# A change to a kernel

A Trainium2 kernel in Tile for eight cores. Each change is traced through the code before it is run; then its result is given, and at the end why.

## The inputs

From the reference program:

~~~python
D_MODEL = 1024
BATCH = 1
SEQ = 512
DEPTH = 1
RMS_EPS = 1e-5
HG_EXPAND = 128
HG_HEADS = D_MODEL // HG_EXPAND
HG_DK = HG_EXPAND
HG_DV = D_MODEL // HG_HEADS
HG_FDIM = HG_HEADS * HG_DK
HG_VW = HG_HEADS * HG_DV
HG_CHUNK = 64
SWA_HEADS = 16
SWA_KV_HEADS = 4
SWA_GROUP = SWA_HEADS // SWA_KV_HEADS
SWA_HEAD_DIM = 64
SWA_QW = SWA_HEADS * SWA_HEAD_DIM
SWA_KW = SWA_KV_HEADS * SWA_HEAD_DIM
SWA_WINDOW = 128
SWA_BLOCK = 128
T5_BUCKETS = 32
T5_MAX_EXACT = 16
T5_MAX_DIST = 128
MEM_LEN = 256
XA_HEADS = 4
XA_HEAD_DIM = D_MODEL // XA_HEADS
N_EXPERTS = 32
TOP_K = 4
D_FF = D_MODEL
SWIGLU_ALPHA = 1.702
SWIGLU_LIMIT = 7.0
MOE_BLOCK = 128
IN_WIDTHS = (HG_FDIM, HG_FDIM, HG_VW, HG_VW, SWA_QW, SWA_KW, SWA_KW, D_MODEL, D_MODEL)
IN_COLS = sum(IN_WIDTHS)
kernel_name = 'hybrid_hgrn2_swa_sink_moe_block'
_drawn_inputs = setup_float32
def setup_float32(seed: int = 0) -> dict:
    key = jax.random.key(0)
    ks = jax.random.split(key, 26)
    L, D, E = DEPTH, D_MODEL, N_EXPERTS
    def nrm(k, shape, scale):
        return scale * jax.random.normal(k, shape, jnp.float32)
    return {
        'x': nrm(ks[0], (BATCH, SEQ, D), 1.0),
        'mem': nrm(ks[1], (BATCH, MEM_LEN, D), 1.0),
        't5_table': nrm(ks[2], (T5_BUCKETS, SWA_HEADS), 0.5),
        'lb_logits': nrm(ks[3], (DEPTH + 1, HG_FDIM), 0.5),
        'norm_mix': 1.0 + nrm(ks[4], (L, D), 0.1),
        'w_in': nrm(ks[5], (L, D, IN_COLS), D ** -0.5),
        'b_gates': nrm(ks[6], (L, 2, D), 0.1),
        'hg_norm_gain': 1.0 + nrm(ks[7], (L, HG_DV), 0.1),
        'swa_sinks': nrm(ks[8], (L, SWA_HEADS), 0.5),
        'w_branch_a': nrm(ks[9], (L, HG_VW, D), HG_VW ** -0.5),
        'w_branch_b': nrm(ks[10], (L, SWA_QW, D), SWA_QW ** -0.5),
        'w_mix_out': nrm(ks[11], (L, D, D), D ** -0.5),
        'norm_xa': 1.0 + nrm(ks[12], (L, D), 0.1),
        'xa_w_q': nrm(ks[13], (L, D, XA_HEADS * XA_HEAD_DIM), D ** -0.5),
        'xa_w_k': nrm(ks[14], (L, D, XA_HEADS * XA_HEAD_DIM), D ** -0.5),
        'xa_w_v': nrm(ks[15], (L, D, XA_HEADS * XA_HEAD_DIM), D ** -0.5),
        'xa_w_o': nrm(ks[16], (L, XA_HEADS * XA_HEAD_DIM, D), (XA_HEADS * XA_HEAD_DIM) ** -0.5),
        'norm_ffn': 1.0 + nrm(ks[17], (L, D), 0.1),
        'w_router': nrm(ks[18], (L, D, E), D ** -0.5),
        'b_router': nrm(ks[19], (L, E), 0.01),
        'w_gate_up': nrm(ks[20], (L, E, D, 2 * D_FF), D ** -0.5),
        'b_gate_up': nrm(ks[21], (L, E, 2 * D_FF), 0.02),
        'w_down': nrm(ks[22], (L, E, D_FF, D), D_FF ** -0.5),
        'b_down': nrm(ks[23], (L, E, D), 0.02),
        'norm_final': 1.0 + nrm(ks[24], (D,), 0.1),
    }
def setup_float32(seed=0):
    import zlib
    import numpy as np
    out = dict(_drawn_inputs(seed))
    spreads = {}
    factors = {'swa_sinks': 4.0, 'b_gate_up': 5.343, 'b_down': 6.09}
    for name, (base, spread) in spreads.items():
        noise = np.random.default_rng([zlib.crc32(name.encode()), seed]).standard_normal(out[name].shape)
        drawn = base * np.exp(spread * noise) if base else spread * noise
        out[name] = jnp.asarray(drawn.astype(out[name].dtype))
    for name, factor in factors.items():
        out[name] = (out[name] * factor).astype(out[name].dtype)
    return out
def setup_inputs():
    return {k: jnp.asarray(v).astype(jnp.bfloat16) for k, v in setup_float32(0).items()}
~~~

## The kernel

This version passes the check below. Parts that the changes do not touch are left out, as marked.

~~~python
import math
import ml_dtypes
import numpy as np
import concourse.bass as bass
from concourse import mybir
BF = mybir.dt.bfloat16
F32 = mybir.dt.float32
A = mybir.ActivationFunctionType
O = mybir.AluOpType
X = mybir.AxisListType.X
GR = [list(range(8))]
S8 = ("core_a", "core_b", "hbm")
C = 96
EPS = 1e-5
NEG = -30000.0
def input_shard_spec():
    return {
        "t5_table": (None, S8),
        "lb_logits": (None, S8),
        "b_gates": (None, None, S8),
        "swa_sinks": (None, S8),
        "xa_w_k": (None, None, S8),
# ... lines 23 to 27 left out
    }
def _bucket(n):
    if n < 16:
        return n
    v = np.log(np.float32(n) / np.float32(16)) / np.float32(math.log(8)) * np.float32(16)
    return min(31, 16 + int(v))
def _consts():
    bf = ml_dtypes.bfloat16
    ident = np.eye(128, dtype=np.float32)
# ... lines 37 to 46 left out
        same = ii[:, None] // (2 * b) == ii[None] // (2 * b)
# ... lines 48 to 54 left out
    fold = np.zeros((128, 128), np.float32)
# ... lines 56 to 59 left out
    iota = np.tile(np.arange(1, C + 1, dtype=np.float32)[None], (128, 1))
    return dict(ident=ident.astype(bf), oh=oh.astype(bf), mask=mask.reshape(128, 768).astype(bf),
                u=u.astype(bf), fold=fold, iota=iota.astype(bf))
def kernel(tc, ins, outs):
    nc = tc.nc
    V, SC, PE, GP, SY = nc.vector, nc.scalar, nc.tensor, nc.gpsimd, nc.sync
    pid = nc.partition_id()
    cst = _consts()
    from contextlib import ExitStack
    with ExitStack() as st:
        pp = st.enter_context(tc.sbuf_pool(name="pp", bufs=1))
        wp = st.enter_context(tc.sbuf_pool(name="wp", bufs=1))
        psum = st.enter_context(tc.psum_pool(name="ps", bufs=8))
        def P(shape, dt, name):
            return pp.tile(shape, dt, name=name)
        def W(shape, dt, name, kb):
            return wp.tile(shape, dt, name=name, offset=int(kb * 1024))
        def ps(name, shape=(128, 512), dt=F32):
            return psum.tile(list(shape), dt, name=name, tag="ps")
        last = []
        def act(out, in_, func, **kw):
            r = SC.activation(out, in_, func, **kw)
            if last and last[-1][0]:
                after(r, last[-1][1], False)
            last.append((False, r))
            return r
        def table(name):
            r = SC.preload_act_table_set(name)
            if last:
                after(r, last[-1][1], False)
            last.append((True, r))
        def mm(out, l, r, start=True, stop=True, **kw):
            return PE.matmul(out, l, r, start=start, stop=stop, **kw)
        def after(w, e, sync=True):
            tc.add_manual_dep(w.ins, e.ins.name, mybir.DependencyInfo(mybir.DependencyClass.Sync if sync else mybir.DependencyClass.NoSync, mybir.DependencyReason.DATA),
                              reason="keep the DMA queue clear for the exchange")
        hist = []
        limit = [1600]
        def ld(out, in_, kb, gate=None):
            d = SY.dma_start(out=out, in_=in_)
            if gate is not None:
                after(d, gate)
            tot = kb
            for p_, k_ in reversed(hist):
                tot += k_
                if tot > limit[0]:
                    after(d, p_)
                    break
            hist.append((d, kb))
            return d
        t5s = P([33, 2], BF, "t5s")
        SC.dma_start(out=t5s[0:32, :], in_=ins["t5_table"][:, :])
        ohc = P([33, 384], BF, "ohc")
        SC.dma_start(out=ohc[:], in_=nc.inline_tensor(cst["oh"], name="c_oh")[:])
        table("natural_log_exp_and_others")
        xs = [W([128, 1024], BF, f"x{t}", 2 * t) for t in range(4)]
        for t in range(4):
            ld(xs[t][:], ins["x"][0, t * 128:(t + 1) * 128, :], 256)
        ident = P([128, 128], BF, "ident")
        SC.dma_start(out=ident[:], in_=nc.inline_tensor(cst["ident"], name="c_ident")[:])
        vecs = P([128, 128], BF, "vecs")
        GP.memset(vecs[:], 0.0)
        row = [0]
        off = {}
        def addv(name, ap, n):
            off[name] = row[0]
            GP.dma_start(out=vecs[row[0]:row[0] + n, :], in_=ap)
            row[0] += n
        addv("mix", ins["norm_mix"][0].rearrange("(k p) -> k p", p=128), 8)
        addv("lb", ins["lb_logits"][:, :], 2)
        addv("bg", ins["b_gates"][0], 2)
        addv("hg", ins["hg_norm_gain"][:, :], 1)
        addv("xa", ins["norm_xa"][0].rearrange("(k p) -> k p", p=128), 8)
        addv("ffn", ins["norm_ffn"][0].rearrange("(k p) -> k p", p=128), 8)
        addv("bgu", ins["b_gate_up"][0].rearrange("e (k p) -> (e k) p", p=128), 64)
        BB = P([128, 2, 768], BF, "BB")
        V.memset(t5s[32:33, :], 1.0)
        tb = P([33, 2, 128], BF, "tb")
        V.tensor_copy(tb[:], t5s[:].unsqueeze(2).to_broadcast([33, 2, 128]))
        scr = nc.dram_tensor("t5scr", [2, 128 * 384], BF)
        for i in range(2):
# ... lines 141 to 144 left out
            GP.dma_start(out=scr[i].rearrange("(p j) -> p j", j=384), in_=vb[:])
            src = bass.AP(scr, i * 128 * 384 + 127, [[383, 128], [0, 3], [1, 256]])
            GP.dma_start(out=BB[:, i].rearrange("p (a b) -> p a b", a=3), in_=src)
            GP.memset(BB[:, i, 0:128], NEG)
        win = {}
        wofs = {}
        def load_win(name, c0, w, kb):
            t = W([128, 8, w], BF, "w_" + name, kb)
            win[name] = t
            ld(t[:], ins["w_in"][0, :, bass.ds(c0, w)].rearrange("(k p) c -> p k c", p=128), 256)
        load_win("hf", pid * 128 + 1024, 128, 112)
        load_win("hq", pid * 128, 128, 114)
        wnat = W([128, 8, 192], BF, "w_nat", 116)
        load_win("sq", pid * 128 + 4096, 128, 121)
        wsk = W([128, 8, 128], BF, "w_sk", 119)
        for i in range(2):
            ld(wsk[:, :, 64 * i:64 * i + 64], ins["w_in"][0, :, bass.ds((pid >> 1) * 64 + 5120, 64)].rearrange("(k p) c -> p k c", p=128), 128)
        ld(wnat[:, :, 0:128], ins["w_in"][0, :, bass.ds(pid * 128 + 2048, 128)].rearrange("(k p) c -> p k c", p=128), 256)
        ld(wnat[:, :, 128:192], ins["w_in"][0, :, bass.ds((pid >> 1) * 64 + 5376, 64)].rearrange("(k p) c -> p k c", p=128), 128)
        load_win("hg", pid * 128 + 3072, 128, 123)
        load_win("ga", pid * 128 + 5632, 128, 125)
        load_win("gb", pid * 128 + 6656, 128, 144)
        mem_t = [W([128, 1024], BF, f"mem{t}", 28 + 2 * t) for t in range(2)]
        for t in range(2):
            ld(mem_t[t][:], ins["mem"][0, t * 128:(t + 1) * 128, :], 256)
        wk = W([128, 8, 128], BF, "wk", 32)
        ld(wk[:], ins["xa_w_k"][0].rearrange("(k p) c -> p k c", p=128), 256)
        wv = W([128, 8, 128], BF, "wv", 34)
        ld(wv[:], ins["xa_w_v"][0].rearrange("(k p) c -> p k c", p=128), 256)
        big = {}
        def load_big(name, key, kb, gate=None):
            t = W([128, 8, 1024], BF, name, kb)
            big[name] = t
            for hf in range(4):
                ld(t[:, 2 * hf:2 * hf + 2, :], ins[key][0, 256 * hf:256 * hf + 256, :].rearrange("(k p) c -> p k c", p=128), 512, gate if hf == 0 else None)
        load_big("wa", "w_branch_a", 48)
        load_big("wb", "w_branch_b", 64)
        xf = P([128, 512], BF, "xf")
        for h in range(2):
            ld(xf[64 * h:64 * h + 64, :], ins["x"][0, bass.ds(pid * 64, 64), 512 * h:512 * h + 512], 64)
        iota = P([128, C], BF, "iota")
        SY.dma_start(out=iota[:], in_=nc.inline_tensor(cst["iota"], name="c_iota")[:])
        uc = P([64, 128], BF, "uc")
        SY.dma_start(out=uc[:], in_=nc.inline_tensor(cst["u"], name="c_u")[:])
        foldc = P([128, 128], F32, "foldc")
        SY.dma_start(out=foldc[:], in_=nc.inline_tensor(cst["fold"], name="c_fold")[:])
        brt = P([128, 32], BF, "brt")
        SY.dma_start(out=brt[:], in_=ins["b_router"][0].partition_broadcast(128))
        gfin = P([128, 512], BF, "gfin")
        for h in range(2):
            SY.dma_start(out=gfin[64 * h:64 * h + 64, :], in_=ins["norm_final"][512 * h:512 * h + 512].partition_broadcast(64))
        wr = P([128, 8, 32], BF, "wr")
        SY.dma_start(out=wr[:], in_=ins["w_router"][0].rearrange("(k p) c -> p k c", p=128))
        load_big("wm", "w_mix_out", 80)
        load_big("wq", "xa_w_q", 96)
        ones = P([128, 128], BF, "ones")
        GP.memset(ones[:], 1.0 / 128)
        one1 = P([64, 128], BF, "one1")
        GP.memset(one1[:], 1.0)
        onesf = P([128, 1], F32, "onesf")
        GP.memset(onesf[:], 1.0)
        maskc = W([128, 6, 128], BF, "maskc", 138)
        GP.dma_start(out=maskc[:].rearrange("p l t -> p (l t)"), in_=nc.inline_tensor(cst["mask"], name="c_mask")[:])
        sinks = P([128, 2], BF, "sinks")
        GP.dma_start(out=sinks[:], in_=ins["swa_sinks"][0].partition_broadcast(128))
        qb, kb_ = {}, {}
        for l, b in enumerate((16, 8, 4, 2, 1)):
# ... lines 212 to 219 left out
        V.memset(oneT[:], 1.0)
        def sigm(out, p, sign, e, bias=None):
            kw = {} if bias is None else {"bias": bias}
            act(e, p, A.Exp, scale=-sign, **kw)
            act(e, e, A.Ln, bias=oneT[:])
            act(out, e, A.Exp, scale=-1.0)
        rs = P([128, 4], F32, "rs")
        junk = W([128, 1024], BF, "junk", 24)
        junk2 = W([128, 1024], BF, "junk2", 26)
        hT = W([128, 8, 512], BF, "hT", 16)
        hn_ = [W([128, 1024], BF, f"hn{t}", 8 + 2 * t) for t in range(4)]
        for t in range(4):
            if t % 2 == 0:
                V.scalar_tensor_tensor(junk[:], xs[t][:], 1.0, xs[t][:], O.mult, O.mult, accum_out=ss[:, t:t + 1])
            else:
                act(junk2[:], xs[t][:], A.Square, accum_out=ss[:, t:t + 1])
            act(rs[:, t:t + 1], ss[:, t:t + 1], A.Ln, scale=1.0 / 1024, bias=epsT[:])
            act(rs[:, t:t + 1], rs[:, t:t + 1], A.Exp, scale=-0.5)
            V.tensor_scalar(hn_[t][:], xs[t][:], rs[:, t:t + 1], None, O.mult)
        vps = ps("vps", (128, 128), BF)
        PE.transpose(vps[:], vecs[:], ident[:])
        vT = P([128, 128], F32, "vT")
        V.tensor_copy(vT[:], vps[:])
        mixg = vT[:, off["mix"]:off["mix"] + 8]
        for t in range(4):
# ... lines 245 to 247 left out
            if t != 1:
                V.tensor_tensor(hT[:, :, t * 128:(t + 1) * 128], pt[:], mixg.unsqueeze(2).to_broadcast([128, 8, 128]), O.mult)
            else:
                for k in range(8):
                    act(hT[:, k, t * 128:(t + 1) * 128], pt[:, k, :], A.Copy, scale=vT[:, off["mix"] + k:off["mix"] + k + 1])
        lb = P([128, 3], F32, "lb")
        dl = P([128, 1], F32, "dl")
        V.tensor_tensor(dl[:], vT[:, off["lb"] + 1:off["lb"] + 2], vT[:, off["lb"]:off["lb"] + 1], O.subtract)
        act(dl[:], dl[:], A.Exp)
        V.tensor_scalar(dl[:], dl[:], 1.0, None, O.add)
        V.reciprocal(lb[:, 0:1], dl[:])
        V.tensor_scalar(lb[:, 1:2], lb[:, 0:1], 1.0, None, O.subtract)
        V.tensor_scalar(lb[:, 2:3], lb[:, 1:2], -1.0, None, O.mult)
        nbg = P([128, 2], F32, "nbg")
        V.tensor_scalar(nbg[:], vT[:, off["bg"]:off["bg"] + 2], -1.0, None, O.mult)
        def projT(w, name):
            p = ps("p_" + name)
            for k in range(8):
                mm(p[:], w[:, k, :], hT[:, k, :], start=k == 0, stop=k == 7)
            return p
        pay = W([128, 8, 4, 64], BF, "pay", 158)
        def t3(ap):
            return ap.rearrange("p (a b) -> p a b", b=64)
        F = lambda name, kb: W([128, 512], F32, name, kb)
        B5 = lambda name, kb: W([128, 512], BF, name, kb)
        p = projT(win["hf"], "hf")
        sg = F("sg", 36)
        sge = F("sge", 46)
        sigm(sg[:], p[:], -1.0, sge[:])
        lf = F("lf", 40)
        V.tensor_scalar(lf[:], sg[:], lb[:, 1:2], 1.0, O.mult, O.add)
        tiny = P([128, 1], F32, "tiny")
        V.memset(tiny[:], 1e-19)
# ... lines 281 to 283 left out
        Gc = F("Gc", 42)
        V.tensor_tensor_scan(Gc[:], onesf[:].to_broadcast([128, 512]), lf[:], 0.0, O.mult, O.add)
        p = projT(win["hq"], "hq")
        sq_ = F("sgq", 44)
        qq = B5("qq", 39)
        sigm(sq_[:], p[:], 1.0, sq_[:])
        V.tensor_tensor(qq[:], sq_[:], p[:], O.mult)
        qT = B5("qT", 137)
        p = projT(win["sq"], "sq")
        act(qT[:], p[:], A.Copy, scale=0.125)
        kT = B5("kT", 136)
        p = projT(wsk, "sk")
        act(kT[:], p[:], A.Copy)
        vn = W([128, 4, 128], BF, "vn", 134)
        svn = W([128, 4, 64], BF, "svn", 135)
        for t2 in range(2):
            p = ps(f"pn{t2}", (128, 2, 192))
            for t in range(2):
                for k in range(8):
                    mm(p[:, t, :], hT[:, k, (2 * t2 + t) * 128:(2 * t2 + t + 1) * 128], wnat[:, k, :], start=k == 0, stop=k == 7)
            V.tensor_copy(vn[:, 2 * t2:2 * t2 + 2, :], p[:, :, 0:128])
            V.tensor_copy(svn[:, 2 * t2:2 * t2 + 2, :], p[:, :, 128:192])
# ... lines 306 to 308 left out
        dfs = {}
        def diff(n):
            b = 256 >> n
            df = dfs[n] = W([128, 512], F32, f"df{b}", 146 + 2 * (n % 2) if n < 7 else 36 + 4 * (n - 7))
            g3 = Gc[:].rearrange("p (a c) -> p a c", c=2 * b)
            (V if n < 7 else GP).tensor_tensor(df[:].rearrange("p (a c) -> p a c", c=2 * b), g3,
                                               g3[:, :, b - 1:b].to_broadcast([128, 512 // (2 * b), 2 * b]), O.subtract)
        def level(n):
            b = 256 >> n
            E = W([128, 512], BF, f"E{b}", 140 + (n % 4))
            def half(t, i):
                return t[:].rearrange("p (a two b) -> p a two b", two=2, b=b)[:, :, i, :]
            if b > 64:
                for a in range(512 // (2 * b)):
                    c0 = 2 * b * a
                    act(E[:, c0 + b:c0 + 2 * b], Gc[:, c0 + b:c0 + 2 * b], A.Exp, bias=nG[:, c0 // 128 + b // 128 - 1:c0 // 128 + b // 128])
                    act(E[:, c0:c0 + b], Gc[:, c0:c0 + b], A.Exp, scale=-1.0, bias=Gc[:, c0 + b - 1:c0 + b])
            else:
                if n not in dfs:
                    diff(n)
# ... lines 329 to 331 left out
            if b > 16:
                big_q[b] = W([128, 512], BF, f"qB{b}", 150 + 2 * n)
                big_k[b] = W([128, 512], BF, f"kB{b}", 151 + 2 * n)
                tq, tk = big_q[b], big_k[b]
            else:
                tq, tk = qb[b], kb_[b]
            V.tensor_tensor(half(tq, 1), half(qq, 1), half(E, 1), O.mult)
            V.tensor_tensor(half(tk, 0), half(kk, 0), half(E, 0), O.mult)
        AX = W([128, 4, 512], BF, "AX", 24)
# ... lines 341 to 396 left out
        sms = {}
        def level_scores(x_):
            n, l = steps[x_]
            if n > 0:
                level(n)
            b = 256 >> n if n > 0 else 0
            dst = sS[x_ % 2]
            tk, tq = (kb_[b], qb[b]) if b else (kk, qq)
            for i in range(4):
                mm(dst[:, i, :], tk[:, i * 128:(i + 1) * 128], tq[:, i * 128:(i + 1) * 128])
            sms[x_] = W([128, 4, 128], BF, f"sm{l}", 12 + x_ % 2)
            V.tensor_tensor(sms[x_][:], dst[:], maskc[:, l:l + 1, :].to_broadcast([128, 4, 128]), O.mult)
# ... lines 409 to 419 left out
        for i in range(2):
            tp = ps(f"pT{i}", (128, 8, 128), BF)
            for n in range(4):
                V.tensor_scalar(Pm[:, i, n, :], Pm[:, i, n, :], den[:, i, n:n + 1], None, O.mult)
                for c in range(2):
                    if n or c:
                        PE.transpose(tp[:, 2 * n + c, :], Pm[:, i, n, c * 128:(c + 1) * 128], ident[:])
            s_ = W([128, 8, 128], BF, f"PT{i}", 4 + 2 * i)
            if i == 0:
                V.tensor_copy(s_[:, 1:8, :], tp[:, 1:8, :])
            else:
                act(s_[:, 1:8, :], tp[:, 1:8, :], A.Copy)
            pT.append(s_)
        pob = ps("pob")
        for i in range(2):
            for n in range(4):
                o_ = pob[64 * i:64 * i + 64, n * 128:(n + 1) * 128]
                if n:
                    mm(o_, svn[:, n - 1, :], pT[i][:, 2 * n, :], start=True, stop=False)
                mm(o_, svn[:, n, :], pT[i][:, 2 * n + 1, :], start=n == 0, stop=True)
        V.tensor_copy(pay[:, :, 1, :], t3(pob[:]))
        for x_ in range(6):
# ... lines 442 to 458 left out
        mm(pss[:], ones[:], o2[:])
        rg = W([128, 512], F32, "rg", 12)
        act(rg[:], pss[:], A.Ln, bias=epsT[:])
        act(rg[:], rg[:], A.Exp, scale=-0.5)
        V.tensor_tensor(pay[:, :, 0, :], t3(og_[:]), t3(rg[:]), O.mult)
        mT = W([128, 8, 256], BF, "mT", 8)
        for t in range(2):
            tp = ps(f"mT{t}", (128, 8, 128), BF)
            for k in range(8):
                PE.transpose(tp[:, k, :], mem_t[t][:, k * 128:(k + 1) * 128], ident[:])
            V.tensor_copy(mT[:, :, t * 128:(t + 1) * 128], tp[:])
        kv = P([128, 512], BF, "kv")
        pk = ps("pk")
        for k in range(8):
            mm(pk[:, 0:256], wk[:, k, :], mT[:, k, :], start=k == 0, stop=k == 7)
        for t in range(2):
            for k in range(8):
                mm(pk[:, 256 + 128 * t:384 + 128 * t], mT[:, k, t * 128:(t + 1) * 128], wv[:, k, :], start=k == 0, stop=k == 7)
        act(kv[:], pk[:], A.Copy)
        kvall = W([128, 8, 512], BF, "kvall", 150)
        def exchange2(d1, s1, kw1, mid, kw2):
            with tc.collective(replica_groups=GR, shared_outs=[d1, kw2["dst"]], sems=2) as cc:
                i1 = cc.remote_dma_broadcast_einops(d1, s1, remote_sem=cc.sems[0], **kw1)
                s2 = mid()
                i2 = cc.remote_dma_broadcast_einops(kw2["dst"], s2, remote_sem=cc.sems[1], **kw2["kw"])
                cc.wait_inc(cc.sems[0], i1, acquire=[d1])
                cc.wait_inc(cc.sems[1], i2, acquire=[kw2["dst"]])
        def exchange(dst, src, **kw):
            with tc.collective(replica_groups=GR, shared_outs=[dst], sems=1) as cc:
                (s,) = cc.sems
                inc = cc.remote_dma_broadcast_einops(dst, src, remote_sem=s, **kw)
                cc.wait_inc(s, inc, acquire=[dst])
        rec = W([128, 8, 256], BF, "rec", 140)
        exchange2(rec[:], pay[:].rearrange("p s a t -> p s (a t)"), dict(rearrange="R p S f -> S p R f"),
                  lambda: kv[:], dict(dst=kvall[:], kw=dict(repeat="R p f -> S p R f")))
        pab = []
        for i, nm in enumerate(("wa", "wb")):
            p = ps("pab" + nm, (128, 8, 64))
            for dt in range(8):
                for r in range(8):
                    ev1 = mm(p[:, dt, :], big[nm][:, r, dt * 128:(dt + 1) * 128], rec[:, r, 64 * i:64 * i + 64], start=r == 0, stop=r == 7)
            pab.append(p)
            if i == 0:
                ev_rec = ev1
        gu_kb, dn_kb = (0, 48, 96, 0), (32, 80, 128, 32)
        wgt = {}
        def load_expert(e, gates=None):
            if e in wgt:
                return wgt[e]
            gu = W([128, 8, 2048], BF, f"gu{e}", gu_kb[e])
            dn = W([128, 8, 1024], BF, f"dn{e}", dn_kb[e])
            wgt[e] = (gu, dn)
            i = 0
            for q in (0, 2, 1, 3):
                for kh in range(2):
                    ld(gu[:, 4 * kh:4 * kh + 4, 512 * q:512 * q + 512],
                       ins["w_gate_up"][0, e, 512 * kh:512 * kh + 512, 512 * q:512 * q + 512].rearrange("(k p) c -> p k c", p=128),
                       512, (gates or {}).get(i))
                    i += 1
            for kh in range(4):
                ld(dn[:, 2 * kh:2 * kh + 2, :], ins["w_down"][0, e, 256 * kh:256 * kh + 256, :].rearrange("(k p) c -> p k c", p=128), 512)
            return gu, dn
        load_big("wo", "xa_w_o", 112, ev_rec)
        load_expert(0)
        ma = pp.tile([128, 8, 64], F32, name="ma", tag="ma")
        mb = pp.tile([128, 8, 64], F32, name="mb", tag="mb")
        mg = W([128, 8, 64], BF, "mg", 164 + 4)
        V.tensor_tensor(ma[:], pab[0][:], rec[:, :, 128:192], O.mult)
        V.tensor_tensor(mb[:], pab[1][:], rec[:, :, 192:256], O.mult)
        V.tensor_tensor(mg[:], ma[:], mb[:], O.add)
        def proj_f(w, lhs, name):
            p = ps(name)
            for k in range(8):
                for h in range(2):
                    mm(p[64 * h:64 * h + 64, :], lhs(k), w[:, k, 512 * h:512 * h + 512], start=k == 0, stop=k == 7)
            return p
        x1 = P([128, 512], F32, "x1")
        p = proj_f(big["wm"], lambda k: mg[:, k, :], "pmix")
        V.tensor_tensor(x1[:], p[:], xf[:], O.add)
        jf = P([128, 512], BF, "jf")
        def rms(xin, name):
            s1 = P([128, 1], F32, "ss_" + name)
            r1 = P([128, 1], F32, "rr_" + name)
            act(jf[:], xin[:], A.Square, accum_out=s1[:])
            pq_ = ps("pr_" + name)
            mm(pq_[:, 0:1], foldc[:], s1[:])
            act(r1[:], pq_[:, 0:1], A.Ln, bias=epsT[:])
            act(r1[:], r1[:], A.Exp, scale=-0.5)
            return r1
        def transpose_f(src, gain, name):
            tp = ps("tp_" + name, (128, 4, 128), BF)
            for j in range(4):
                PE.transpose(tp[:, j, :], src[:, j * 128:(j + 1) * 128], ident[:])
            o_ = P([128, 4, 2, 64], BF, "tf_" + name)
            V.tensor_tensor(o_[:], tp[:].rearrange("p j (h t) -> p j h t", h=2),
                            gain.rearrange("p (h j) -> p j h", h=2).unsqueeze(3).to_broadcast([128, 4, 2, 64]), O.mult)
            return o_
        r1 = rms(x1, "xa")
        hx = W([128, 512], BF, "hx", 164 + 5)
        V.tensor_scalar(hx[:], x1[:], r1[:], None, O.mult)
        hxT = transpose_f(hx, vT[:, off["xa"]:off["xa"] + 8], "xa")
        pq = ps("pq", (128, 8, 64))
# ... lines 561 to 563 left out
        qx = W([128, 8, 64], BF, "qx", 164 + 6)
        act(qx[:], pq[:], A.Copy, scale=1.0 / 16)
        psx = ps("psx", (128, 2, 256))
        for hl in range(2):
# ... lines 568 to 573 left out
        Px = W([128, 2, 256], BF, "Px", 164 + 7)
        V.tensor_reduce(mxx[:], psx[:], X, O.max, negate=True)
        for hl in range(2):
            act(Px[:, hl, :], psx[:, hl, :], A.Exp, bias=mxx[:, hl:hl + 1], accum_out=dnx[:, hl:hl + 1])
        V.reciprocal(dnx[:], dnx[:])
        tpx = ps("tpx", (128, 2, 2, 128), BF)
        for hl in range(2):
            V.tensor_scalar(Px[:, hl, :], Px[:, hl, :], dnx[:, hl:hl + 1], None, O.mult)
            for m in range(2):
                PE.transpose(tpx[:, hl, m, :], Px[:, hl, m * 128:(m + 1) * 128], ident[:])
        PTx = W([128, 2, 2, 2, 64], BF, "PTx", 164 + 8)
        V.tensor_copy(PTx[:].rearrange("p a b c d -> p (a b c d)"), tpx[:].rearrange("p a b c -> p (a b c)"))
# ... lines 586 to 593 left out
        x2 = pp.tile([128, 512], F32, name="x2", tag="mb")
        V.tensor_tensor(x2[:], p[:], x1[:], O.add)
        r2 = rms(x2, "ffn")
        hf_ = P([128, 512], BF, "hf_")
        V.tensor_scalar(hf_[:], x2[:], r2[:], None, O.mult)
        hall = W([128, 8, 512], BF, "hall", 144)
        gl = P([128, 8, 4], F32, "gl")
        def router():
            hfT = transpose_f(hf_, vT[:, off["ffn"]:off["ffn"] + 8], "ffn")
            hfD = P([128, 8, 2, 64], BF, "hfD")
            for h in range(2):
                V.tensor_copy(hfD[:, 4 * h:4 * h + 4, :, :], hfT[:, :, h:h + 1, :].to_broadcast([128, 4, 2, 64]))
            pl = ps("pl")
            for k in range(8):
                mm(pl[:, 0:32], hfD[:, k].rearrange("p a t -> p (a t)"), wr[:, k, :], start=k == 0, stop=k == 7)
            lg = P([128, 32], F32, "lg")
            V.tensor_tensor(lg[:], pl[:, 0:32], brt[:], O.add)
            m8 = P([128, 8], F32, "m8")
            V.max(m8[:], lg[:])
            nm0 = P([128, 1], F32, "nm0")
            V.tensor_scalar(nm0[:], m8[:, 0:1], -1.0, None, O.mult)
            eg = P([128, 32], F32, "eg")
            act(eg[:], lg[:], A.Exp, bias=nm0[:])
            V.memset(m8[:, 4:8], 3e38)
            rep = P([128, 32], F32, "rep")
            V.match_replace(rep[:], m8[:], lg[:], -3e38)
            V.tensor_scalar(rep[:], rep[:], -2e38, None, O.is_lt)
            gsum = P([128, 1], F32, "gsum")
            V.scalar_tensor_tensor(eg[:], eg[:], 1.0, rep[:], O.mult, O.mult, accum_out=gsum[:])
            V.reciprocal(gsum[:], gsum[:])
            V.tensor_scalar(eg[:], eg[:], gsum[:], None, O.mult)
            return eg[:]
        exchange2(hall[:], hf_[:], dict(repeat="R p f -> S p R f"), router,
                  dict(dst=gl[:], kw=dict(rearrange="R p (S e) -> S p R e")))
        msk = P([128, 32], BF, "msk")
        gl2 = gl[:].rearrange("p r e -> p (r e)")
        ev_gl = V.tensor_scalar(msk[:], gl2, 0.0, None, O.is_gt)
        ppos = ps("ppos")
        mm(ppos[:, 0:32], uc[:], msk[0:64, :], start=True, stop=False)
        for j in range(1, 8):
            mm(ppos[:, 4 * j:32], one1[:], msk[0:64, 0:32 - 4 * j], start=False, stop=j == 7)
        load_expert(1, {0: ev_gl})
        limit[0] = 4096
        p1 = P([128, 8, 4], BF, "p1")
        V.scalar_tensor_tensor(p1[:].rearrange("p r e -> p (r e)"), ppos[:, 0:32], 1.0, msk[:], O.add, O.mult)
        oh = W([128, 8, 4, C], BF, "ohot", 152)
        xg = W([128, 8, 4 * C], BF, "xg", 168)
        og = W([64, 8, 4, C + 1], BF, "og", 160)
        for ep in range(2):
            e0 = 2 * ep
            for r0 in range(0, 8, 2):
                V.tensor_tensor(oh[:, r0:r0 + 2, e0:e0 + 2], iota[:].unsqueeze(1).unsqueeze(1).to_broadcast([128, 2, 2, C]),
                                p1[:, r0:r0 + 2, e0:e0 + 2].unsqueeze(3).to_broadcast([128, 2, 2, C]), O.is_equal)
            for j in range(4):
# ... lines 648 to 652 left out
                for h in range(2):
                    k = 4 * h + j
                    gcol = vT[:, off["ffn"] + k:off["ffn"] + k + 1]
                    if h == 0:
                        V.tensor_scalar(xg[:, k, e0 * C:(e0 + 2) * C], pg[h][:, 0:2 * C], gcol, None, O.mult)
                    else:
                        act(xg[:, k, e0 * C:(e0 + 2) * C], pg[h][:, 0:2 * C], A.Copy, scale=gcol)
        GP.tensor_copy(og[:, :, :, C], gl[0:64])
        def gated(e0):
            V.tensor_tensor(og[:, :, e0:e0 + 2, 0:C], oh[0:64, :, e0:e0 + 2],
                            gl[0:64, :, e0:e0 + 2].unsqueeze(3).to_broadcast([64, 8, 2, C]), O.mult)
        table("exp_and_others")
        ys, ogts = [], []
        for e in range(4):
            gu, dn = load_expert(e)
            aT = pp.tile([128, 8, C], BF, name=f"aT{e}", tag=f"aT{e % 2}")
            bo = off["bgu"] + 16 * e
            for q in range(2):
                pgl, pln = ps(f"g{e}{q}", (128, 4, C)), ps(f"l{e}{q}", (128, 4, C))
                for dst, c0 in ((pgl, 512 * q), (pln, 1024 + 512 * q)):
                    for c in range(4):
                        for k in range(8):
                            mm(dst[:, c, :], gu[:, k, c0 + 128 * c:c0 + 128 * c + 128], xg[:, k, e * C:(e + 1) * C], start=k == 0, stop=k == 7)
                g_ = pp.tile([128, 4, C], BF, name=f"gg{e}{q}", tag=f"gg{q}")
                l_ = pp.tile([128, 4, C], BF, name=f"ll{e}{q}", tag=f"ll{q}")
                s_ = pp.tile([128, 4, C], BF, name=f"sg{e}{q}", tag=f"sg{q}")
                V.tensor_tensor(g_[:], pgl[:], vT[:, bo + 4 * q:bo + 4 * q + 4].unsqueeze(2).to_broadcast([128, 4, C]), O.add)
                V.tensor_scalar(g_[:], g_[:], 7.0, None, O.min)
                act(s_[:], g_[:], A.Tanh, scale=0.851)
                V.tensor_tensor(l_[:], pln[:], vT[:, bo + 8 + 4 * q:bo + 12 + 4 * q].unsqueeze(2).to_broadcast([128, 4, C]), O.add)
                V.tensor_scalar(l_[:], l_[:], 7.0, -7.0, O.min, O.max)
                V.scalar_tensor_tensor(g_[:], s_[:], 1.0, g_[:], O.add, O.mult)
                V.scalar_tensor_tensor(aT[:, 4 * q:4 * q + 4, :], l_[:], 1.0, g_[:], O.add, O.mult)
            if e == 0:
                gated(0)
                gated(2)
            ye = W([128, 1024], BF, f"ye{e}", 152 + 2 * e)
            GP.dma_start(out=ye[C:C + 1, :], in_=ins["b_down"][0, e:e + 1, :])
            for h in range(2):
                py = ps(f"py{e}{h}")
                for k in range(8):
                    mm(py[0:C, :], aT[:, k, :], dn[:, k, 512 * h:512 * h + 512], start=k == 0, stop=k == 7)
                if h == 0:
                    act(ye[0:C, 0:512], py[0:C, :], A.Copy, scale=0.5)
                else:
                    V.tensor_scalar(ye[0:C, 512:1024], py[0:C, :], 0.5, None, O.mult)
            ys.append(ye)
            pog = ps(f"pog{e}", (128, 8, 64), BF)
            for r in range(8):
                PE.transpose(pog[0:C + 1, r, :], og[:, r, e, :], ident[0:64, 0:64])
            ogt = W([C + 1, 512], BF, f"ogt{e}", 164 + e)
            act(ogt[:], pog[0:C + 1].rearrange("p r t -> p (r t)"), A.Copy)
            ogts.append(ogt)
        table("natural_log_exp_and_others")
        x3 = pp.tile([128, 512], F32, name="x3", tag="ma")
        parts = [W([128, 8, 256], BF, f"part{q}", 48 + 4 * q) for q in range(2)]
        precs = [W([128, 8, 256], BF, f"prec{q}", 56 + 4 * q) for q in range(2)]
        with tc.collective(replica_groups=GR, shared_outs=[t[:] for t in precs], sems=2) as cc:
            inc = []
            for q in range(2):
                for s2 in range(4):
                    p = ps(f"pc{q}{s2}", (128, 2, 256))
                    for s in range(2):
                        for e in range(4):
                            for h in range(2):
                                t0 = 64 * (2 * s2 + s)
                                mm(p[64 * h:64 * h + 64, s, :], ogts[e][:, t0:t0 + 64],
                                   ys[e][0:C + 1, 512 * h + 256 * q:512 * h + 256 * q + 256], start=e == 0, stop=e == 3)
                    if s2 % 2:
                        V.tensor_copy(parts[q][:, 2 * s2:2 * s2 + 2, :], p[:])
                    else:
                        act(parts[q][:, 2 * s2:2 * s2 + 2, :], p[:], A.Copy)
                inc.append(cc.remote_dma_broadcast_einops(precs[q][:], parts[q][:], remote_sem=cc.sems[q], rearrange="R p S f -> S p R f"))
            for q in range(2):
                cc.wait_inc(cc.sems[q], inc[q], acquire=[precs[q][:]])
        for q in range(2):
            pf = ps(f"pf{q}", (128, 256))
            for r in range(8):
                mm(pf[:], ident[:], precs[q][:, r, :], start=r == 0, stop=r == 7)
            V.tensor_tensor(x3[:, 256 * q:256 * q + 256], pf[:], x2[:, 256 * q:256 * q + 256], O.add)
        r3 = rms(x3, "fin")
        fos = [P([128, 256], BF, f"fo{q}") for q in range(2)]
        fins = [W([128, 8, 256], BF, f"fin{q}", 64 + 4 * q) for q in range(2)]
        with tc.collective(replica_groups=GR, shared_outs=[t[:] for t in fins], sems=2) as cc:
            inc = []
            for q in range(2):
                V.scalar_tensor_tensor(fos[q][:], x3[:, 256 * q:256 * q + 256], r3[:], gfin[:, 256 * q:256 * q + 256], O.mult, O.mult)
                inc.append(cc.remote_dma_broadcast_einops(fins[q][:], fos[q][:], remote_sem=cc.sems[q], repeat="R p f -> S p R f"))
            for q in range(2):
                cc.wait_inc(cc.sems[q], inc[q], acquire=[fins[q][:]])
        ov = outs[0][0].rearrange("(r t) (h q f) -> h q t r f", t=64, h=2, q=2)
        for q in range(2):
            SY.dma_start(out=ov[0, q], in_=fins[q][0:64])
            SC.dma_start(out=ov[1, q], in_=fins[q][64:128])
~~~

## The check

Each version is built for the chip and then run in the instruction-level simulator with its race detector on. The run must end, and the outputs must be finite and agree with the reference within bounds. A version can fail by a data race, a semaphore race, a deadlock, NaN or inf, wrong values, a read of memory that it has not written, or a refusal by the build. The simulator fills memory that was never written with NaN and refuses most reads of bytes that still belong to an earlier tile. Tile gives a tile its slot at its first write; tiles of one tag take their slots in the order in which the code first writes them, while other ready work may be reordered; a deadlock over slots is found when the kernel is built.

## Change 1, to the kernel above

~~~diff
--- before.py
+++ after.py
@@ -156,9 +156,9 @@
         load_win("hq", pid * 128, 128, 114)
         wnat = W([128, 8, 192], BF, "w_nat", 116)
         load_win("sq", pid * 128 + 4096, 128, 121)
-        wsk = W([128, 8, 128], BF, "w_sk", 119)
-        for i in range(2):
-            ld(wsk[:, :, 64 * i:64 * i + 64], ins["w_in"][0, :, bass.ds((pid >> 1) * 64 + 5120, 64)].rearrange("(k p) c -> p k c", p=128), 128)
+        wsk = W([128, 8, 64], BF, "w_sk", 119)
+        if True:
+            ld(wsk[:], ins["w_in"][0, :, bass.ds((pid >> 1) * 64 + 5120, 64)].rearrange("(k p) c -> p k c", p=128), 128)
         ld(wnat[:, :, 0:128], ins["w_in"][0, :, bass.ds(pid * 128 + 2048, 128)].rearrange("(k p) c -> p k c", p=128), 256)
         ld(wnat[:, :, 128:192], ins["w_in"][0, :, bass.ds((pid >> 1) * 64 + 5376, 64)].rearrange("(k p) c -> p k c", p=128), 128)
         load_win("hg", pid * 128 + 3072, 128, 123)
@@ -168,33 +168,36 @@
         for t in range(2):
             ld(mem_t[t][:], ins["mem"][0, t * 128:(t + 1) * 128, :], 256)
         wk = W([128, 8, 128], BF, "wk", 32)
-        ld(wk[:], ins["xa_w_k"][0].rearrange("(k p) c -> p k c", p=128), 256)
+        ld(wk[:], ins["xa_w_k"][0].rearrange("(p k) c -> p k c", p=128), 256)
         wv = W([128, 8, 128], BF, "wv", 34)
-        ld(wv[:], ins["xa_w_v"][0].rearrange("(k p) c -> p k c", p=128), 256)
+        ld(wv[:], ins["xa_w_v"][0].rearrange("(p k) c -> p k c", p=128), 256)
         big = {}
+        small = []
         def load_big(name, key, kb, gate=None):
             t = W([128, 8, 1024], BF, name, kb)
             big[name] = t
             for hf in range(4):
                 ld(t[:, 2 * hf:2 * hf + 2, :], ins[key][0, 256 * hf:256 * hf + 256, :].rearrange("(k p) c -> p k c", p=128), 512, gate if hf == 0 else None)
+                if small:
+                    SY.dma_start(**small.pop(0))
+        xf = P([128, 512], BF, "xf")
+        for h in range(2):
+            small.append(dict(out=xf[64 * h:64 * h + 64, :], in_=ins["x"][0, bass.ds(pid * 64, 64), 512 * h:512 * h + 512]))
+        iota = P([128, C], BF, "iota")
+        small.append(dict(out=iota[:], in_=nc.inline_tensor(cst["iota"], name="c_iota")[:]))
+        uc = P([64, 128], BF, "uc")
+        small.append(dict(out=uc[:], in_=nc.inline_tensor(cst["u"], name="c_u")[:]))
+        foldc = P([128, 128], F32, "foldc")
+        small.append(dict(out=foldc[:], in_=nc.inline_tensor(cst["fold"], name="c_fold")[:]))
+        brt = P([128, 32], BF, "brt")
+        small.append(dict(out=brt[:], in_=ins["b_router"][0].partition_broadcast(128)))
+        gfin = P([128, 512], BF, "gfin")
+        for h in range(2):
+            small.append(dict(out=gfin[64 * h:64 * h + 64, :], in_=ins["norm_final"][512 * h:512 * h + 512].partition_broadcast(64)))
+        wr = P([128, 8, 32], BF, "wr")
+        small.append(dict(out=wr[:], in_=ins["w_router"][0].rearrange("(k p) c -> p k c", p=128)))
         load_big("wa", "w_branch_a", 48)
         load_big("wb", "w_branch_b", 64)
-        xf = P([128, 512], BF, "xf")
-        for h in range(2):
-            ld(xf[64 * h:64 * h + 64, :], ins["x"][0, bass.ds(pid * 64, 64), 512 * h:512 * h + 512], 64)
-        iota = P([128, C], BF, "iota")
-        SY.dma_start(out=iota[:], in_=nc.inline_tensor(cst["iota"], name="c_iota")[:])
-        uc = P([64, 128], BF, "uc")
-        SY.dma_start(out=uc[:], in_=nc.inline_tensor(cst["u"], name="c_u")[:])
-        foldc = P([128, 128], F32, "foldc")
-        SY.dma_start(out=foldc[:], in_=nc.inline_tensor(cst["fold"], name="c_fold")[:])
-        brt = P([128, 32], BF, "brt")
-        SY.dma_start(out=brt[:], in_=ins["b_router"][0].partition_broadcast(128))
-        gfin = P([128, 512], BF, "gfin")
-        for h in range(2):
-            SY.dma_start(out=gfin[64 * h:64 * h + 64, :], in_=ins["norm_final"][512 * h:512 * h + 512].partition_broadcast(64))
-        wr = P([128, 8, 32], BF, "wr")
-        SY.dma_start(out=wr[:], in_=ins["w_router"][0].rearrange("(k p) c -> p k c", p=128))
         load_big("wm", "w_mix_out", 80)
         load_big("wq", "xa_w_q", 96)
         ones = P([128, 128], BF, "ones")
@@ -292,7 +295,10 @@
         p = projT(win["sq"], "sq")
         act(qT[:], p[:], A.Copy, scale=0.125)
         kT = B5("kT", 136)
-        p = projT(wsk, "sk")
+        p = ps("p_sk")
+        for k in range(8):
+            for i in range(2):
+                mm(p[64 * i:64 * i + 64, :], wsk[:, k, :], hT[:, k, :], start=k == 0, stop=k == 7)
         act(kT[:], p[:], A.Copy)
         vn = W([128, 4, 128], BF, "vn", 134)
         svn = W([128, 4, 64], BF, "svn", 135)
@@ -465,7 +471,7 @@
         for t in range(2):
             tp = ps(f"mT{t}", (128, 8, 128), BF)
             for k in range(8):
-                PE.transpose(tp[:, k, :], mem_t[t][:, k * 128:(k + 1) * 128], ident[:])
+                PE.transpose(tp[:, k, :], mem_t[t][:].rearrange("p (c k) -> p k c", k=8)[:, k, :], ident[:])
             V.tensor_copy(mT[:, :, t * 128:(t + 1) * 128], tp[:])
         kv = P([128, 512], BF, "kv")
         pk = ps("pk")
@@ -502,7 +508,7 @@
                 ev_rec = ev1
         gu_kb, dn_kb = (0, 48, 96, 0), (32, 80, 128, 32)
         wgt = {}
-        def load_expert(e, gates=None):
+        def load_expert(e, gate=None):
             if e in wgt:
                 return wgt[e]
             gu = W([128, 8, 2048], BF, f"gu{e}", gu_kb[e])
@@ -513,10 +519,10 @@
                 for kh in range(2):
                     ld(gu[:, 4 * kh:4 * kh + 4, 512 * q:512 * q + 512],
                        ins["w_gate_up"][0, e, 512 * kh:512 * kh + 512, 512 * q:512 * q + 512].rearrange("(k p) c -> p k c", p=128),
-                       512, (gates or {}).get(i))
+                       512, gate)
                     i += 1
             for kh in range(4):
-                ld(dn[:, 2 * kh:2 * kh + 2, :], ins["w_down"][0, e, 256 * kh:256 * kh + 256, :].rearrange("(k p) c -> p k c", p=128), 512)
+                ld(dn[:, 2 * kh:2 * kh + 2, :], ins["w_down"][0, e, 256 * kh:256 * kh + 256, :].rearrange("(k p) c -> p k c", p=128), 512, gate)
             return gu, dn
         load_big("wo", "xa_w_o", 112, ev_rec)
         load_expert(0)
@@ -532,7 +538,7 @@
                 for h in range(2):
                     mm(p[64 * h:64 * h + 64, :], lhs(k), w[:, k, 512 * h:512 * h + 512], start=k == 0, stop=k == 7)
             return p
-        x1 = P([128, 512], F32, "x1")
+        x1 = pp.tile([128, 512], F32, name="x1", tag="x1")
         p = proj_f(big["wm"], lambda k: mg[:, k, :], "pmix")
         V.tensor_tensor(x1[:], p[:], xf[:], O.add)
         jf = P([128, 512], BF, "jf")
@@ -600,7 +606,7 @@
         gl = P([128, 8, 4], F32, "gl")
         def router():
             hfT = transpose_f(hf_, vT[:, off["ffn"]:off["ffn"] + 8], "ffn")
-            hfD = P([128, 8, 2, 64], BF, "hfD")
+            hfD = pp.tile([128, 8, 2, 64], BF, name="hfD", tag="hfD")
             for h in range(2):
                 V.tensor_copy(hfD[:, 4 * h:4 * h + 4, :, :], hfT[:, :, h:h + 1, :].to_broadcast([128, 4, 2, 64]))
             pl = ps("pl")
@@ -632,8 +638,9 @@
         mm(ppos[:, 0:32], uc[:], msk[0:64, :], start=True, stop=False)
         for j in range(1, 8):
             mm(ppos[:, 4 * j:32], one1[:], msk[0:64, 0:32 - 4 * j], start=False, stop=j == 7)
-        load_expert(1, {0: ev_gl})
         limit[0] = 4096
+        load_expert(1, ev_gl)
+        load_expert(2, ev_gl)
         p1 = P([128, 8, 4], BF, "p1")
         V.scalar_tensor_tensor(p1[:].rearrange("p r e -> p (r e)"), ppos[:, 0:32], 1.0, msk[:], O.add, O.mult)
         oh = W([128, 8, 4, C], BF, "ohot", 152)
@@ -663,6 +670,15 @@
                             gl[0:64, :, e0:e0 + 2].unsqueeze(3).to_broadcast([64, 8, 2, C]), O.mult)
         table("exp_and_others")
         ys, ogts = [], []
+        def combine(es_, q, s2):
+            p = ps(f"pc{es_[0]}{q}{s2}", (128, 2, 256))
+            for s in range(2):
+                for e in es_:
+                    for h in range(2):
+                        t0 = 64 * (2 * s2 + s)
+                        mm(p[64 * h:64 * h + 64, s, :], ogts[e][:, t0:t0 + 64],
+                           ys[e][0:C + 1, 512 * h + 256 * q:512 * h + 256 * q + 256], start=e == es_[0], stop=e == es_[-1])
+            return p
         for e in range(4):
             gu, dn = load_expert(e)
             aT = pp.tile([128, 8, C], BF, name=f"aT{e}", tag=f"aT{e % 2}")
@@ -700,28 +716,30 @@
             pog = ps(f"pog{e}", (128, 8, 64), BF)
             for r in range(8):
                 PE.transpose(pog[0:C + 1, r, :], og[:, r, e, :], ident[0:64, 0:64])
-            ogt = W([C + 1, 512], BF, f"ogt{e}", 164 + e)
-            act(ogt[:], pog[0:C + 1].rearrange("p r t -> p (r t)"), A.Copy)
+            if e % 2 == 0:
+                ogp = pp.tile([128, 2, 512], BF, name=f"ogp{e}", tag=("x1", "hfD")[e // 2])
+            ogt = ogp[0:C + 1, e % 2, :]
+            act(ogt, pog[0:C + 1].rearrange("p r t -> p (r t)"), A.Copy)
             ogts.append(ogt)
+            if e == 1:
+                acc = W([128, 2, 8, 256], F32, "acc", 48)
+                for q in range(2):
+                    for s2 in range(4):
+                        p = combine((0, 1), q, s2)
+                        if s2 % 2:
+                            V.tensor_copy(acc[:, q, 2 * s2:2 * s2 + 2, :], p[:])
+                        else:
+                            act(acc[:, q, 2 * s2:2 * s2 + 2, :], p[:], A.Copy)
         table("natural_log_exp_and_others")
         x3 = pp.tile([128, 512], F32, name="x3", tag="ma")
-        parts = [W([128, 8, 256], BF, f"part{q}", 48 + 4 * q) for q in range(2)]
-        precs = [W([128, 8, 256], BF, f"prec{q}", 56 + 4 * q) for q in range(2)]
+        parts = [W([128, 8, 256], BF, f"part{q}", 64 + 4 * q) for q in range(2)]
+        precs = [W([128, 8, 256], BF, f"prec{q}", 72 + 4 * q) for q in range(2)]
         with tc.collective(replica_groups=GR, shared_outs=[t[:] for t in precs], sems=2) as cc:
             inc = []
             for q in range(2):
                 for s2 in range(4):
-                    p = ps(f"pc{q}{s2}", (128, 2, 256))
-                    for s in range(2):
-                        for e in range(4):
-                            for h in range(2):
-                                t0 = 64 * (2 * s2 + s)
-                                mm(p[64 * h:64 * h + 64, s, :], ogts[e][:, t0:t0 + 64],
-                                   ys[e][0:C + 1, 512 * h + 256 * q:512 * h + 256 * q + 256], start=e == 0, stop=e == 3)
-                    if s2 % 2:
-                        V.tensor_copy(parts[q][:, 2 * s2:2 * s2 + 2, :], p[:])
-                    else:
-                        act(parts[q][:, 2 * s2:2 * s2 + 2, :], p[:], A.Copy)
+                    p = combine((2, 3), q, s2)
+                    V.tensor_tensor(parts[q][:, 2 * s2:2 * s2 + 2, :], p[:], acc[:, q, 2 * s2:2 * s2 + 2, :], O.add)
                 inc.append(cc.remote_dma_broadcast_einops(precs[q][:], parts[q][:], remote_sem=cc.sems[q], rearrange="R p S f -> S p R f"))
             for q in range(2):
                 cc.wait_inc(cc.sems[q], inc[q], acquire=[precs[q][:]])
@@ -732,7 +750,7 @@
             V.tensor_tensor(x3[:, 256 * q:256 * q + 256], pf[:], x2[:, 256 * q:256 * q + 256], O.add)
         r3 = rms(x3, "fin")
         fos = [P([128, 256], BF, f"fo{q}") for q in range(2)]
-        fins = [W([128, 8, 256], BF, f"fin{q}", 64 + 4 * q) for q in range(2)]
+        fins = [W([128, 8, 256], BF, f"fin{q}", 80 + 4 * q) for q in range(2)]
         with tc.collective(replica_groups=GR, shared_outs=[t[:] for t in fins], sems=2) as cc:
             inc = []
             for q in range(2):
~~~

### Trace

1. The diff, hunk by hunk.
 - `wsk` shrinks to [128,8,64] (1 KiB at 119), with one load instead of two.
 - `wk` and `wv` load as `(p k)`. The nine small SY loads go into a list `small`, popped inside `load_big`.
 - `p_sk` becomes two 64-column matmuls per k.
 - The `mem_t` transposes read with a column step of 8.
 - `load_expert` takes one `gate`, applied to all 12 loads.
 - `x1` gets tag "x1" and `hfD` gets tag "hfD".
 - `limit[0] = 4096` moves up, and `load_expert(2, ev_gl)` is added.
 - `combine` is added. `ogt` becomes a slice of `ogp`, in tag x1 or hfD. `acc` (F32, at 48) is filled at e==1.
 - `parts` move to 64 and 68, `precs` to 72 and 76. The sum is now V.tensor_tensor of PSUM and `acc`.
 - `fins` move to 80 and 84.

2. `wsk`. Formerly columns 64..127 duplicated columns 0..63. Now `mm(p[64 * i:64 * i + 64, :], wsk[:, k, :], hT[:, k, :], start=k == 0, ...)` writes the same 64 rows to both halves. Does the i=1 start at k=0 clear the bits of i=0? Output i=0 covers quadrants 0 and 1, and i=1 covers 2 and 3. The Trainium skill's PSUM page says a first matmul clears bits only in the quadrants written, so the groups are independent. k=0, 3 and 7 run i=0 then i=1 and accumulate properly. `kT` holds the same values as before.

3. `wk` as `(p k)`: wk[p,k,:] is row 8p+k. The transposed operand is `mem_t[t][:].rearrange("p (c k) -> p k c", k=8)[:, k, :]`, so output partition c holds memory column 8c+k. For k=0, c=1 that is column 8, and wk[1,0] is row 8. For k=7, c=127 it is 1023, and wk[127,7] is row 1023. The contraction pairs equal indices for `wk` and for `wv`, both of which use `mT`. The step of 8 bf16 stays inside a partition and the PSUM output is still contiguous. Nothing else reads `mT` in the printed lines.

4. The `small` list. Entries: xf 2, iota, uc, foldc, brt, gfin 2, wr, nine in all. Is one left unissued? `wa` pops four and `wb` pops four; the ninth, `wr`, goes at the first trip of `wm`. The list is then empty and `wq` and `wo` pop nothing. All are written under their names before `x1`, `rms` and `router` read them. The two xf loads also leave `hist`, which only throttles.

5. Tags x1 and hfD. Sizes per partition: x1 512·4 = 2048 B, hfD 8·2·64·2 = 2048 B, ogp 2·512·2 = 2048 B; the pool does not grow. `ogp0` is first written at `act(ogt, ...)` for e=0, and needs x1 released. x1's readers are `rms(x1, "xa")`, the `hx` scaling and the `x2` add, all long before. `ogp2` needs hfD released, whose readers are the `pl` matmuls in the router. Neither release depends on an ogp, so no slot cycle arises. At e=1 `ogp` is still ogp0; at e=3 it is ogp2. Only rows 0..96 are written and `ogts[e][:, t0:t0+64]` reads exactly those 97.

6. The old `ogt0` at 164. `og` takes 8·4·97·2 = 6208 B, so 160 to 166.06 KiB, and overlaps it. Formerly ogt0 therefore had to wait until pog3's transposes had read `og`; up to four pog tiles were held in the eight PSUM slots, leaving four for the rest. In the new code the ogts are away from `og`, so ogt0 and ogt1 can run at once. This removes a wait that would have been fatal for a combine at e==1, where ogts 0 and 1 are needed before pog3 exists.

7. `acc`: 2·8·256·4 = 16384 B, 48 to 64. gu1 is 8·2048·2 = 32 KiB, 48 to 80, with last readers the expert 1 gate and linear matmuls. The acc writes follow in code and depend on py1, which depends on those. gu3 and dn3 sit at 0..48, gu2 and dn2 at 96..144, so nothing lands on acc before its reads. `parts` 64..72, `precs` 72..80 and `fins` 80..88 (over dn1, read by py1) are mutually disjoint and disjoint from acc.

8. Can a peer write `precs` while this core still reads gu1? The collective lists precs in `shared_outs`, and the old precs at 56 also lay in gu1; the peer sends only inside that collective, whose acquisition of precs must follow gu1's release. fins over dn1 has the same form.

9. The early `load_expert(2, ev_gl)`. Bytes 96..144 were held by, among others, wq (96..112), wo (112..128), the win tiles, vn, svn, kT, qT, maskc (138..139.5) and rec (140..144). Does any have a reader traced after this point? wq and wo end at pq and the xa output, before x2; rec ends at mg. After it, oh is at 152, og at 160, xg at 168, ye at 152..160, hall at 144..152: none overlaps. The SY queue holds experts 1 and 2 behind ev_gl, which needs only the exchange and router, whose loads are all earlier. The throttle points backward only. Expert 3's loads come after and wait for gu0's readers alone.

10. `combine`. For each s, e runs (0,1) or (2,3) with h inside. h=0 and h=1 lie in different quadrants; s=0 closes before s=1 starts in the same bank. The tile is 2·256·4 = 2048 B, one bank. start falls at es_[0], stop at es_[-1]. K is 97 on both operands, and ye row 96 comes from the GP load. PSUM names pc0.., pc2.. are distinct. The evacuation of each needs only acc or parts, so the eight slots turn over.

11. The new add `V.tensor_tensor(parts..., p[:], acc..., O.add)` has one PSUM and one SBUF input, equal shapes [128,2,256], legal for VectorE. Experts 0 to 3 sum once each.

12. The table order. The last `table(...)` follows the ogt3 act, whose pog3 is first written after the first writes of py3, hence likely after expert 3's Tanh. The acc acts use Copy, which the skill puts in every set. The first act after the table is now the Square in `rms(x3, "fin")`, then Ln and Exp in the loaded set.

13. No fault was found. The riskiest new access is `acc` over gu1 while the expert loop goes on; it closes on `combine((0, 1), q, s2)` depending on ye1, so on every gu1 read. The ogp reuse closes on x1's last read in the x2 add. Lines left out (561-563, 586-593) are taken to hold only the attention work. The forecast is a pass.

Verdict before the run: it passes the check (chance of passing: 88 in 100).

### Result

The version passed the check.

## Why change 1 passed

A near version deadlocked:

~~~text
concourse.bass_interp.DeadlockException: Deadlock detected!
Tile ogt0_1579 (needed by I-1580, InstActivation from kernel.py::81) is waiting for a slot of tag 'offset=167936 bytes=1024 bufs=1 align_bytes=32' of pool 'wp' (bufs=1); live tiles on the bytes of that tag's free slots: og_1222.
Tile ogt1_1765 (needed by I-1766, InstActivation from kernel.py::81) is waiting for a slot of tag 'offset=168960 bytes=1024 bufs=1 align_bytes=32' of pool 'wp' (bufs=1); live tiles on the bytes of that tag's free slots: og_1222.
If tiles on the same bytes must be live at the same time, give one of them other bytes, for example with offset= or a larger ring window.
[cut]
~~~

From that version to this one:

~~~diff
--- before.py
+++ after.py
@@ -539,5 +539,5 @@
                     mm(p[64 * h:64 * h + 64, :], lhs(k), w[:, k, 512 * h:512 * h + 512], start=k == 0, stop=k == 7)
             return p
-        x1 = P([128, 512], F32, "x1")
+        x1 = pp.tile([128, 512], F32, name="x1", tag="x1")
         p = proj_f(big["wm"], lambda k: mg[:, k, :], "pmix")
         V.tensor_tensor(x1[:], p[:], xf[:], O.add)
@@ -607,5 +607,5 @@
         def router():
             hfT = transpose_f(hf_, vT[:, off["ffn"]:off["ffn"] + 8], "ffn")
-            hfD = P([128, 8, 2, 64], BF, "hfD")
+            hfD = pp.tile([128, 8, 2, 64], BF, name="hfD", tag="hfD")
             for h in range(2):
                 V.tensor_copy(hfD[:, 4 * h:4 * h + 4, :, :], hfT[:, :, h:h + 1, :].to_broadcast([128, 4, 2, 64]))
@@ -717,6 +717,8 @@
             for r in range(8):
                 PE.transpose(pog[0:C + 1, r, :], og[:, r, e, :], ident[0:64, 0:64])
-            ogt = W([C + 1, 512], BF, f"ogt{e}", 164 + e)
-            act(ogt[:], pog[0:C + 1].rearrange("p r t -> p (r t)"), A.Copy)
+            if e % 2 == 0:
+                ogp = pp.tile([128, 2, 512], BF, name=f"ogp{e}", tag=("x1", "hfD")[e // 2])
+            ogt = ogp[0:C + 1, e % 2, :]
+            act(ogt, pog[0:C + 1].rearrange("p r t -> p (r t)"), A.Copy)
             ogts.append(ogt)
             if e == 1:
~~~

The place where this could most easily have broken is the early `combine((0, 1), q, s2)` inside the expert loop, which needs `ogts[0]` and `ogts[1]` before experts 2 and 3 run. In the near version those tiles were `W([C + 1, 512], BF, f"ogt{e}", 164 + e)`, so `ogt0` starts at byte 167936 and `ogt1` at 168960. `og` starts at 163840 and takes 8·4·97·2 = 6208 bytes, so it ends at 170048 and covers both. The message says so: each waits for its bytes while `og_1222` is live.

`og` is released only after the `pog3` transposes read `og[:, r, e, :]`. Tiles of tag "ps" are first written in code order, so `pog3` comes after the combine's `pc` tiles, whose matmuls read `ogt0`. The message names the overlap; this rest of the cycle follows from code and the stated slot order.

`ogp = pp.tile([128, 2, 512], BF, name=f"ogp{e}", tag=("x1", "hfD")[e // 2])` breaks it. `x1` is last read, in printed lines, by the `x2` add, and `hfD` by the `pl` matmuls, both before the loop; each slot is 2048 bytes, as is `ogp`. The kernel before change 1 kept the overlap safely because its combine came after the loop, so its `pc` tiles followed `pog3` in first-write order and `og` could be released first.

On a chip. No chip run of this version is shown, and a pass in the simulator leaves that open.

The trace in hindsight. Step 6 decided it: it saw that `og` covers `ogt0`, and that an early combine needs ogts 0 and 1 before `pog3`; the near run confirms this. Step 5 closed the replacement slots. Step 13 named `acc` over `gu1` as riskiest, though the wait the near version died on was the ogt one.

One step is false. Step 9: expert 3's loads "wait for gu0's readers alone". `dn3` sits at 32 KiB on `dn0`, so its loads also wait for `dn0`'s readers, the `py0` matmuls. The same step ends `rec` at `mg`; its last printed read is the `mb` product one line earlier, and nothing turns on that.

Step 9's ends for wq and wo rest on left-out lines, as does step 13; step 8 guessed how `precs` is acquired. The passing run shows no fault in them in the simulator.

To carry over. When a change moves the readers of a tile earlier, check whether that tile shares bytes with one still live, and whether that one's last reader comes later in the same tag's first-write order.
